# A change to a kernel

A Trainium2 kernel in raw Bass. Each change is traced through the code before it is run; then its result is given, and at the end why.

## The inputs

From the reference program:

~~~python
D_MODEL = 1024
BATCH = 1
SEQ = 256
DEPTH = 2
GRID_W = 64
CTX_LEN = 256
N_MIXERS = 4
EPS = 1e-6
ROPE_THETA = 10000.0
Q_BLOCK = 128
FNET_GROUPS = 8
FNET_GROUP_DIM = D_MODEL // FNET_GROUPS
DIFF_HEAD_DIM = 64
DIFF_HEADS = D_MODEL // (2 * DIFF_HEAD_DIM)
HGRN_EXPAND = 128
HGRN_HEADS = D_MODEL // HGRN_EXPAND
HGRN_HEAD_V = D_MODEL // HGRN_HEADS
HGRN_FORGET_DIM = HGRN_HEADS * HGRN_EXPAND
HGRN_CHUNK = 64
GQA_HEAD_DIM = 128
GQA_Q_HEADS = D_MODEL // GQA_HEAD_DIM
GQA_KV_HEADS = 2
GQA_GROUP = GQA_Q_HEADS // GQA_KV_HEADS
D_FF = -(-8 * D_MODEL // (3 * 256)) * 256
N_FNET_LAYERS = len(range(0, DEPTH, N_MIXERS))
N_DIFF_LAYERS = len(range(1, DEPTH, N_MIXERS))
N_HGRN_LAYERS = len(range(2, DEPTH, N_MIXERS))
N_GQA_LAYERS = len(range(3, DEPTH, N_MIXERS))
DEPTH_2 = 1
N_META = 16
MLA_HEADS = 8
MLA_NOPE = 128
MLA_ROPE = 64
MLA_V = 128
MLA_Q_RANK = 256
MLA_KV_RANK = 256
MLA_WIDTH = MLA_HEADS * MLA_V
ROPE_BASE = 10000.0
NA_HEADS = 16
NA_HEAD_DIM = 64
def setup_inputs(seed=0):
    out = dict(first_inputs(seed))
    for name, value in second_inputs(seed + 1).items():
        if name != "x":
            out[name + "_2"] = value
    return out
def setup_inputs(seed=0):
    import zlib
    import numpy as np
    out = dict(_drawn_inputs(seed))
    spreads = {}
    factors = {'fnet_b_out': 7.473,
     'diff_q_gain': 8.0,
     'diff_k_gain': 8.0,
     'diff_lambda': 2.975,
     'diff_subln_gain': 5.308,
     'norm_w_2': 5.962,
     'q_lat_norm_w_2': 8.0,
     'kv_lat_norm_w_2': 8.0,
     'mla_qn_w_2': 8.0,
     'mla_qpe_w_2': 8.0,
     'mla_kn_w_2': 8.0,
     'mla_kpe_w_2': 8.0,
     'na_q_norm_w_2': 8.0,
     'na_k_norm_w_2': 8.0,
     'na_meta_bias_2': 3.872}
    for name, (base, spread) in spreads.items():
        noise = np.random.default_rng([zlib.crc32(name.encode()), seed]).standard_normal(out[name].shape)
        drawn = base * np.exp(spread * noise) if base else spread * noise
        out[name] = jnp.asarray(drawn.astype(out[name].dtype))
    for name, factor in factors.items():
        out[name] = (out[name] * factor).astype(out[name].dtype)
    return out
~~~

## The kernel

This version passes the check below. Parts that the changes do not touch are left out, as marked.

~~~python
import math
from contextlib import ExitStack
import numpy as np
import concourse.bass as bass
from concourse import mybir
F32 = mybir.dt.float32
F32R = mybir.dt.float32r
ACT = mybir.ActivationFunctionType
ALU = mybir.AluOpType
AX_X = mybir.AxisListType.X
P = 128
D = 1024
KD = D // P
L = 256
LC = 256
NT = L + LC
GRID_W = 64
ROWS = L // GRID_W
# ... lines 19 to 24 left out
N_META = 16
L2 = L + N_META
MLA_HEADS, MLA_NOPE, MLA_ROPE, MLA_V, MLA_RANK = 8, 128, 64, 128, 256
NA_HEADS, NA_DIM, NA_WIN_R, NA_WIN_C = 16, 64, 8, 16
# ... lines 29 to 32 left out
AHEAD = SPLIT_SLOTS
SLAB = 2048
HALF = SLAB // 2
IN_QLAT, IN_KVLAT, IN_KPE, IN_GMLA = 0, 256, 512, 576
# ... lines 37 to 42 stand in the diff
    half = np.kron(np.eye(2), np.ones((64, 64)))
    rot = np.zeros((P, P))
    for m in range(P):
        if m % 64 < 32:
# ... lines 47 to 60 left out
    col = np.tile(np.arange(GRID_W, dtype=f32), ROWS)
    ang = np.concatenate([row[:, None] * inv, col[:, None] * inv], -1).astype(f32).T
    ang_d = np.tile(ang, (4, 1))
    inv = (f32(10000.0) ** (-(np.arange(0, MLA_ROPE, 2, dtype=f32) / f32(MLA_ROPE)))).astype(f32)
    pos = np.concatenate([np.arange(N_META, L2), np.arange(N_META)]).astype(f32)
# ... lines 66 to 71 left out
    return {
        "ident": eye, "ones": np.ones((P, P)), "half": half, "rot": rot,
        "cos_d": np.cos(ang_d), "sin_d": np.sin(ang_d), "cos_m": np.cos(ang_m), "sin_m": np.sin(ang_m),
        "mask": mask, "fold": (np.arange(P)[:, None] % 2 == np.arange(2)) & (np.arange(P)[:, None] < 4),
        "dft_g": dft_g, "cos_l": cos_l, "nsin_l": nsin_l,
    }
# ... lines 78 to 83 stand in the diff
PAR_ROWS = {"norm_gain": 4 * KD, "fnet_b": KD, "norm_w": KD, "q_lat": 2, "kv_lat": 2, "subln": 1, "dq": 1,
            "dk": 1, "qn": 1, "kn": 1, "qpe": 1, "kpe": 1, "naq": 1, "nak": 1, "lam_a": 1, "lam_b": 1,
            "c": KD, "c_ctx": KD}
PAR_AT = {}
for _name, _n in PAR_ROWS.items():
    PAR_AT[_name] = sum(PAR_ROWS[x] for x in list(PAR_ROWS)[:list(PAR_ROWS).index(_name)])
N_PAR = sum(PAR_ROWS.values())
N_ADA = 2 * 6 * KD
# ... lines 92 to 99 stand in the diff
        at += n
# ... lines 101 to 106 stand in the diff
        def sb(name, shape, dt=F32):
            return ctx.enter_context(nc.sbuf_tensor(name, shape, dt))
        def sem(name):
# ... lines 110 to 112 left out
        x_ctx = sb("x_ctx", [P, KD, LC])
        x_meta = sb("x_meta", [P, KD, N_META])
        HW = L2 + L
# ... lines 116 to 123 left out
        tab = sb("tab", [P, KEPT])
        ex = sb("ex", [P, 2, 2, 512])
# ... lines 126 to 128 left out
        t1 = sb("t1", [P, L2])
# ... lines 130 to 143 left out
        meta_b = sb("meta_b", [P, NA_HEADS * N_META])
        subg = sb("subg", [P, 1])
        T, at = {}, 0
        for name in list(TABLE_COLS)[:N_KEPT]:
            T[name] = tab[:, at:at + TABLE_COLS[name]]
            at += TABLE_COLS[name]
        def view(at, n, pattern=None, **kw):
            v = big[:, at:at + n]
            return v.rearrange(pattern, **kw) if pattern else v
        xin = view(0, 4096, "p (t d) -> p t d", t=4)
        h32 = view(4096, 4096, "p (k n) -> p k n", k=KD)
        uv = view(8192, 2048, "p (s t c) -> p s t c", s=2, t=4)
        dft_g = view(10240, 2 * P)
        cos_l = view(10240 + 2 * P, 2 * L, "p (t n) -> p t n", t=2)
        nsin_l = view(10240 + 2 * P + 2 * L, 2 * L, "p (t n) -> p t n", t=2)
        dq = view(0, 2048, "p (h n) -> p h n", h=8)
        dk = view(2048, 4096, "p (h n) -> p h n", h=8)
        dv = view(6144, 4096, "p (t e) -> p t e", t=4)
        qn = view(0, 2048, "p (h n) -> p h n", h=8)
        qp = view(2048, 2048, "p (h n) -> p h n", h=8)
        kn = view(4096, 8 * L2, "p (h n) -> p h n", h=8)
        kp = view(6272, L2)
        mv = view(6544, 3072, "p (t e) -> p t e", t=3)
        mg = view(9616, 2048, "p (h n) -> p h n", h=8)
# ... lines 168 to 178 stand in the diff
        s_rows = sem("rows_landed")
        s_tab = sem("tables_landed")
        s_xin = sem("x_landed")
# ... lines 182 to 184 left out
        used = sem("half_used")
        s_turn = sem("turned")
# ... lines 187 to 195 left out
        s_sq = sem("norm_squared")
# ... lines 197 to 213 left out
        s_as = sem("act_split")
# ... lines 215 to 220 left out
        s_ucp = sem("unit_copied")
# ... lines 222 to 245 left out
        def positive(eng, s, value):
            if type(value) is int and value <= 0:
                return
            eng.wait_ge(s, value)
        def raw_half(at):
            g, half = divmod(at, 2)
            v = raw[:, g % RAW_SLOTS, :]
            if G["ffn0_out"] <= g < G["ffn0_out"] + 11 or G["ffn1_out"] <= g < G["ffn1_out"] + 11 \
                    or g >= G["out2"]:
# ... lines 255 to 262 stand in the diff
            _, n, k = raw_half(at)
            v = which[:, at % SPLIT_SLOTS, 0:n]
            return v.rearrange("p (k n) -> p k n", k=k) if k > 1 else v
# ... lines 266 to 273 left out
        def load_slab(sp, g, at, src, k, n):
            positive(sp, split, 2 * (g - RAW_SLOTS + 1))
            sp.dma_start(raw[:, at % RAW_SLOTS, 0:k * n].rearrange("p (k n) -> p k n", k=k),
                         src.rearrange("(k p) n -> p k n", p=P)).then_inc(landed[at % RAW_SLOTS], 16)
# ... lines 278 to 291 left out
        def mod_parts(layer, n, ctx_too):
# ... lines 293 to 295 left out
            if ctx_too:
                parts.append((lambda k: x_ctx[:, k, :], L, LC, lambda k: gsc[:, layer, n, k, 1:2],
                              lambda k: ada[:, layer, sec * KD + k, 1:2]))
            return parts
        NORMS = {
# ... lines 301 to 311 left out
        BASE, SPLIT_BASE, at = {}, {}, 0
# ... lines 313 to 332 left out
        def norm_rstd(act, link, name):
            tiles, dim, parts, _, _ = NORMS[name]
# ... lines 335 to 341 left out
        def norm_round(act, name):
            tiles, _, parts, hi, _ = NORMS[name]
            for k in range(tiles):
                act.wait_ge(s_mul, BASE[name] + k + 1)
                at = 0
                for _, off, w, _, shift in parts:
                    ins = nc.scalar.activation(hi[:, k, off:off + w], nrm[:, k % 2, at:at + w], ACT.Identity,
                                               bias=shift(k) if shift else 0.0)
# ... lines 350 to 357 left out
        def norm_dve(dve, name):
            tiles, _, parts, hi, lo = NORMS[name]
            b, sb_ = BASE[name], SPLIT_BASE[name]
            dve.wait_ge(s_rstd, ORDER.index(name) + 1)
# ... lines 362 to 372 left out
            def shifted(k):
# ... lines 374 to 377 left out
                for _, off, w, _, shift in parts:
                    src = nrm[:, k % 2, at:at + w]
                    if hi is None:
                        ins = nc.vector.tensor_scalar(h32[:, k, off:off + w], src, shift(k), None, ALU.add)
                    else:
                        ins = nc.vector.scalar_tensor_tensor(
                            out=lo[:, k, off:off + w], in0=src, scalar=shift(k) if shift else 0.0,
# ... lines 385 to 392 left out
        def norm_sum(pe, name, k):
            tiles, _, parts, _, _ = NORMS[name]
            pe.wait_ge(s_sq, BASE[name] + k + 1)
            for bank, a, b in SUMS[name]:
                ins = nc.tensor.matmul(ps[:, bank, 0:b - a], T["ones"], sq[:, k % 2, a:b], start=(k == 0),
# ... lines 398 to 402 left out
        def unit(kind, q, k, col, cols, width, frees, **kw):
            return dict(kind=kind, q=q, k=k, col=col, cols=cols, w=width, frees=frees, **kw)
        def seg(dst, a, b):
            return (dst, a, b)
        DIFF_UNITS, LAT_UNITS, GATE_UNITS, MLA_UNITS, NA_UNITS = [], [], [], [], []
        for h in range(8):
            DIFF_UNITS.append(unit("head", 2 * G["diff_k"] + h, KD, 0, P, NT, 1,
                                   red="half", dim=64, gain="dk", rope=("cos_d", "sin_d", L),
                                   out=[seg(dk[:, h, L:NT], L, NT)], dst=dk[:, h, 0:L]))
        for h in range(8):
            DIFF_UNITS.append(unit("head", 2 * G["diff_q"] + h, KD, 0, P, L, 1,
                                   red="half", dim=64, gain="dq", rope=("cos_d", "sin_d", L), out=[],
                                   dst=dq[:, h, :]))
        for s in range(4):
# ... lines 417 to 446 stand in the diff
            NA_UNITS.append(unit("head", 2 * G["naq"] + m, KD, 0, P, L, 1, red="half",
                                 dim=64, gain="naq", rope=None, out=[seg(nq[:, m, :], 0, L)]))
        for m in range(8):
            NA_UNITS.append(unit("head", 2 * G["nak"] + m, KD, 0, P, L2, 1, red="half",
# ... lines 451 to 461 stand in the diff
        n_unit = n_head = n_rope = n_copy = n_mid = 0
        for phase in PHASES:
            for u in phase:
# ... lines 465 to 468 left out
                if u["kind"] == "head":
                    u["h"] = n_head
                    n_head += 1
                    if u["rope"]:
# ... lines 473 to 478 left out
        ROPED = [u for u in ALL_UNITS if u.get("rope")]
        def unit_out(u):
            bank = u["u"] % 3
            if u["kind"] == "token":
# ... lines 483 to 489 left out
        def unit_start(pe, u, first_of_half):
            if first_of_half:
                pe.wait_ge(split, u["q"] + 1)
            if u["u"] >= 3:
                v = ALL_UNITS[u["u"] - 3]
                if v["kind"] == "head":
                    pe.wait_ge(s_unrm, v["h"] + 1)
                else:
                    pe.wait_ge(s_ucp, v["c"] + 1)
        def unit_tile(u, k):
            mh, ml = (ah, al) if "src" in u else (hh, hl)
            off = u.get("src", 0)
            o = unit_out(u)
            q = u["q"]
            first, last = k == 0, k == u["k"] - 1
            if u["kind"] == "token":
                tok = slice(u["tok"], u["tok"] + u["w"])
                if u["col"] is None:
                    def cols(w):
                        return tile_of(w, q, 2, 512)[:, k, :].rearrange("p (h two e) -> p h two e", h=2,
                                                                        two=2)[:, :, 1, :]
                else:
                    def cols(w):
                        at = (q - 1) % SPLIT_SLOTS
                        return w[:, at:at + 2, k * P:(k + 1) * P]
                oo = o.rearrange("p (h e) -> p h e", h=2)
                nc.tensor.matmul(oo, mh[:, k, tok], cols(wh), start=first, stop=False)
                nc.tensor.matmul(oo, mh[:, k, tok], cols(wl), start=False, stop=False)
                ins = nc.tensor.matmul(oo, ml[:, k, tok], cols(wh), start=False, stop=last)
            elif q == 2 * G["kpe"] + 1:
                at = q - 1 + k // 4
                m = slice(off, off + u["w"])
# ... lines 522 to 528 stand in the diff
                ins = product(o, whv[:, k, c], wlv[:, k, c], mh[:, k, m], ml[:, k, m], first, last)
            if last:
                if u["frees"]:
                    ins.then_inc(used, u["frees"])
                else:
                    ins.then_inc(s_unit, 1)
        def units_pe(pe, phase, h_base=None, before=0):
            for i in range(len(phase) + 2):
                if i == 0 and h_base is not None:
                    for u in phase[:2]:
                        unit_start(pe, u, True)
                    for k in range(KD):
                        pe.wait_ge(s_h, h_base + k + 1)
                        for u in phase[:2]:
                            unit_tile(u, k)
                elif before <= i < len(phase) and (i > 1 or h_base is None):
                    unit_start(pe, phase[i], i == 0 or phase[i - 1]["q"] != phase[i]["q"])
                    for k in range(phase[i]["k"]):
                        unit_tile(phase[i], k)
                if 1 <= i <= len(phase) and phase[i - 1]["kind"] == "head":
                    u = phase[i - 1]
                    h, m = u["h"], u["cols"]
                    pe.wait_ge(s_usq, h + 1)
                    positive(pe, s_urs, h - 1)
                    nc.tensor.matmul(ps[0:m, 3 + h % 2, 0:u["w"]], T[u["red"]][0:m, 0:m],
                                     sq[0:m, h % 2, 0:u["w"]], start=True, stop=True).then_inc(s_usum, 1)
                if 2 <= i and phase[i - 2].get("rope"):
                    u = phase[i - 2]
                    m, w = u["cols"], u["rope"][2]
                    pe.wait_ge(s_unrm, u["h"] + 1)
                    positive(pe, s_urdy, u["r"] - 1)
                    nc.tensor.matmul(ps[0:m, 5 + u["r"] % 2, 0:w], T["rot"][0:m, 0:m],
                                     nrm[0:m, u["h"] % 2, 0:w], start=True, stop=True).then_inc(s_urot, 1)
        def units_act(act, link, phase):
            for i in range(len(phase) + 1):
                if i < len(phase):
                    u = phase[i]
                    unit_done(act, u)
                    if u["kind"] == "head":
# ... lines 568 to 570 left out
                    else:
                        f = ACT.Silu if u["kind"] == "silu" else ACT.Copy
                        nc.scalar.activation(u["dst"], unit_out(u), f).then_inc(s_ucp, 1)
                    if u["frees"]:
                        round_next(act, u["q"] + 1 - u["frees"], u["frees"])
                if i >= 1 and phase[i - 1]["kind"] == "head":
# ... lines 577 to 580 left out
                    link(nc.scalar.activation(rstd[0:m, 1, 0:w], ps[0:m, 3 + u["h"] % 2, 0:w], ACT.Ln,
                                              bias=eps_c[0:m, 0:1], scale=1.0 / u["dim"]))
                    nc.scalar.activation(rstd[0:m, 0, 0:w], rstd[0:m, 1, 0:w], ACT.Exp,
                                         scale=-0.5).then_inc(s_urs, 1)
        def units_dve(dve, link, phase):
            for i in range(len(phase) + 2):
# ... lines 587 to 605 left out
                if i >= 2 and phase[i - 2].get("rope"):
                    u = phase[i - 2]
                    m = u["cols"]
                    cos, sin, w = u["rope"]
# ... lines 610 to 616 left out
                    nc.vector.tensor_tensor(u["dst"], t1[0:m, 0:w], tile, ALU.add).then_inc(s_urdy, 1)
            done = [u for u in phase if u.get("rope")]
            if done:
                dve.wait_ge(s_urdy, done[-1]["r"] + 1)
        def chunk_plan(keys):
            return [(a, min(P, keys - a)) for a in range(0, keys, P)]
        ATT = {
            "diff": dict(heads=8, maps=2, keys=NT, scale=DIFF_DIM ** -0.5, pair=1),
            "mla": dict(heads=8, maps=1, keys=L2, scale=(MLA_NOPE + MLA_ROPE) ** -0.5, pair=1),
            "na": dict(heads=16, maps=1, keys=L2, scale=NA_DIM ** -0.5, pair=2),
        }
        step_base = head_base = group_base = map_base = 0
        for name, a in ATT.items():
            a.update(name=name, steps=2 * a["heads"], s0=step_base, h0=head_base, g0=group_base, m0=map_base)
            a["groups"] = a["heads"] // a["pair"]
# ... lines 632 to 635 left out
        def scores_of(a, h, t, c):
            q = slice(t * P, (t + 1) * P)
            if a["name"] == "diff":
                r = slice(64 * c, 64 * c + 64)
                return [(dq[r, h, q], dk[r, h, :])]
            if a["name"] == "mla":
                return [(qn[:, h, q], kn[:, h, :]), (qp[0:MLA_ROPE, h, q], kp[0:MLA_ROPE, :])]
            r = slice(64 * (h % 2), 64 * (h % 2) + 64)
            off = N_META if t == 0 else 0
            return [(nq[r, h // 2, q], nkx[r, h // 2, off:off + L2])]
        def chunks_of(a, t):
            if a["name"] == "na" and t == 1:
# ... lines 648 to 656 stand in the diff
            return ps[:, 6 + f % 2, 0:L]
        def att_pe(pe, a, tail=None):
            for i in range(a["steps"] + 6):
                if i < a["steps"]:
                    h, t = divmod(i, 2)
                    if i >= 2:
                        if a["name"] == "na":
# ... lines 664 to 666 left out
                    for c in range(a["maps"]):
                        pairs = scores_of(a, h, t, c)
                        for j, (w, m) in enumerate(pairs):
                            ins = nc.tensor.matmul(ps[:, score_bank(a, i, c), 0:a["keys"]], w, m,
                                                   start=(j == 0), stop=(j == len(pairs) - 1))
                    ins.then_inc(s_sc, 1)
                if i % 2 == 1 and 0 <= (i - 5) // 2 < a["heads"]:
                    h = (i - 5) // 2
                    f = h // a["pair"]
                    pe.wait_ge(s_trc, a["s0"] + 2 * h + 2)
                    if h % a["pair"] == 0:
                        positive(pe, s_on, a["g0"] + f - 1)
                    part = P // a["pair"]
                    row = h % a["pair"] * part
# ... lines 681 to 687 stand in the diff
                if 2 <= i < a["steps"] + 2:
                    j0 = i - 2
                    pe.wait_ge(s_w, a["s0"] + j0 + 1)
# ... lines 691 to 697 left out
        def sub_sum(pe, a, h):
            pe.wait_ge(s_osq, h + 1)
            nc.tensor.matmul(ps[:, 6 + h % 2, L:2 * L], T["ones"], sq[:, h % 2, 0:L], start=True,
                             stop=True).then_inc(s_osum, 1)
        def att_act(act, link, a):
            diff = a["name"] == "diff"
            for i in range(a["steps"] + 10):
                if i < a["steps"]:
                    for c in range(a["maps"]):
                        act.wait_ge(s_mx, a["s0"] + i + 1)
                        src = ex[:, i % 2, 1, 0:a["keys"]] if a["name"] == "na" else \
                            ps[:, score_bank(a, i, c), 0:a["keys"]]
                        positive(act, s_tr, a["s0"] + i - 1)
                        nc.scalar.activation(ex[:, i % 2, c, 0:a["keys"]], src, ACT.Exp,
                                             bias=nm[:, i % 2, c:c + 1],
                                             accum_out=sm[:, i % 2, c:c + 1]).then_inc(s_ex, 1)
                if 2 <= i < a["steps"] + 2:
                    j0 = i - 2
                    h, t = divmod(j0, 2)
                    act.wait_ge(s_tr, a["s0"] + j0 + 1)
                    if h >= 2:
# ... lines 719 to 728 stand in the diff
                if diff and i % 2 == 1 and 0 <= (i - 5) // 2 < a["heads"]:
                    h = (i - 5) // 2
                    act.wait_ge(s_pv, a["h0"] + h + 1)
                    positive(act, s_osum, h - 1)
                    nc.scalar.activation(sq[:, h % 2, 0:L], o_psum(a, h), ACT.Square).then_inc(s_osq, 1)
                if diff and i % 2 == 0 and 0 <= (i - 6) // 2 < a["heads"]:
# ... lines 735 to 737 left out
                    link(nc.scalar.activation(rstd[:, 1, 0:L], ps[:, 6 + h % 2, L:2 * L], ACT.Ln, bias=eps_c[:, 0:1],
# ... lines 739 to 741 left out
                f, rest = divmod(i - (8 if diff else 2 * a["pair"] + 4), 2 * a["pair"])
                if rest == 0 and 0 <= f < a["groups"]:
                    o_round(act, a, f)
        def o_out(a, f, which):
            return which[:, f, L2:L2 + L] if a["name"] == "mla" else which[:, f, 0:L]
# ... lines 747 to 753 left out
        def att_dve(dve, link, mark, a):
            diff, na = a["name"] == "diff", a["name"] == "na"
            n = a["keys"]
# ... lines 757 to 759 left out
            def weights(i, inverted):
                j = i % 2
                dve.wait_ge(v_ch, inverted)
                if diff:
# ... lines 764 to 774 left out
            for i in range(a["steps"] + 10):
                if i < a["steps"]:
                    dve.wait_ge(s_sc, a["s0"] + i + 1)
                    if na:
# ... lines 779 to 781 left out
                        nc.vector.tensor_tensor(ex[:, i % 2, 1, 0:n], ps[:, score_bank(a, i, 0), 0:n],
                                                bias[:, h % 2, off:off + n], ALU.add).then_inc(s_sb, 1)
# ... lines 784 to 806 left out
                else:
                    per = 2 * a["pair"]
                    f, rest = divmod(i - per - 3, per)
                    if rest == 0 and 0 <= f < a["groups"]:
                        dve.wait_ge(s_pv, a["h0"] + a["pair"] * (f + 1))
# ... lines 812 to 824 left out
        def outproj_pe(pe, halves, n, base, norm, first_wait, between=None, before=()):
# ... lines 826 to 850 left out
        def _(sp):
            def load(g, src, k, n):
                load_slab(sp, g, g, src, k, n)
            sp.dma_start(rows[0:N_PAR, P:2 * P], d["params"]).then_inc(s_rows, 16)
            sp.dma_start(tab[:, 0:FIRST], d["tables"][:, 0:FIRST]).then_inc(s_rows, 16)
            sp.dma_start(rows[0:N_ADA, 0:P], d["b_ada"]).then_inc(s_rows, 16)
            for s in range(24):
                if s == RAW_SLOTS:
# ... lines 859 to 861 left out
                    sp.dma_start(h32[0:N_META, 0:2, :].rearrange("p a b -> p (a b)"), d["meta_tokens_2"])\
                        .then_inc(s_xin, 16)
                load(G["ada0"] + s, d["w_ada"][0, :, s * 256:(s + 1) * 256], KD, 256)
            for m in range(0, KD, 2):
                load(FNET_OUT_Q[m] // 2, d["fnet_w_out"][0, :, m * P:(m + 2) * P], KD, 256)
                if m in (2, 4):
                    load(FNET_OUT_Q[m] // 2 + 1, d["w_ada"][1, :, (m - 2) * P:m * P], KD, 256)
            def ffn0_turn(i):
                g = G["ffn0_in"]
                for j, (w, lay, col) in enumerate(((d["ffn_w_in"], 0, i * 256), (d["w_ada"], 1, i * 512 + 512),
                                                   (d["ffn_w_in"], 0, i * 256 + D_FF),
                                                   (d["w_ada"], 1, i * 512 + 768))):
                    load_slab(sp, g + 4 * i + j, g + j, w[lay, :, bass.ds(col, 256)], KD, 256)
# ... lines 875 to 886 left out
            for g, col in ((G["diff_k"], D), (G["diff_q"], 0), (G["diff_v"], 2 * D)):
                for s in range(4):
                    load(g + s, d["diff_w_in"][0, :, col + s * 256:col + (s + 1) * 256], KD, 256)
            for s in range(4):
                load(G["diff_out"] + s, d["diff_w_out"][0, :, s * 256:(s + 1) * 256], KD, 256)
# ... lines 892 to 895 left out
            ffn1(0, 0, G["ffn1_in"])
            with sp.Fori(0, 5) as i:
                for t in range(2):
# ... lines 899 to 915 stand in the diff
                load(G["out2"] + s, d["w_out_2"][0, s * 256:(s + 1) * 256, :], 2, D)
            for t in range(2):
                sp.wait_ge(s_fo, t + 1)
# ... lines 919 to 922 left out
        def _(pool):
            pool.wait_ge(s_xin, 48)
            pool.dma_start(tab[:, FIRST:], d["tables"][:, FIRST:]).then_inc(s_tab, 16)
            pool.dma_start(big[:, 10240:10240 + FOURIER], d["fourier"]).then_inc(s_tab, 16)
            pool.dma_start(meta_b[:, :], d["meta_bias"].to_broadcast([P, NA_HEADS * N_META])
                           if False else bass.AP(tensor=d["meta_bias"].tensor, offset=0,
                                                 ap=[[0, P], [1, NA_HEADS * N_META]])).then_inc(s_metab, 16)
            pool.wait_ge(s_metab, 16)
            pool.wait_ge(s_tab, 32)
            pool.wait_ge(s_on, ATT["mla"]["g0"] + ATT["mla"]["groups"])
            flat = NA_HEADS * REL_R * REL_C
            for half in range(2):
                first = flat - 1 - (NA_HEADS - 1) * REL_R * REL_C - (NA_WIN_R - 1 - 2 - half) * REL_C \
                    - (NA_WIN_C - 1) - (RUN - 1)
                pool.dma_start(runs[64 * half:64 * half + 64, :, :],
                               bass.AP(tensor=d["rel_bias_rev"].tensor, offset=first,
                                       ap=[[1, 64], [REL_R * REL_C, NA_HEADS], [1, RUN]])).then_inc(s_runs, 16)
            pool.wait_ge(s_runs, 32)
            for h in range(NA_HEADS):
# ... lines 942 to 948 stand in the diff
                    nc.gpsimd.tensor_copy(bias[:, s, c:c + N_META], meta_b[:, h * N_META:(h + 1) * N_META])
                nc.gpsimd.tensor_tensor(
                    bias[:, s, N_META:N_META + SLOTS_R * GRID_W].rearrange("p (j c) -> p j c", j=SLOTS_R),
                    run, mask, ALU.add).then_inc(s_bias, 1)
        @block.scalar
        def _(act):
# ... lines 955 to 971 left out
            for k in range(KD):
                act.wait_ge(s_turn, 3 + k)
                nc.scalar.activation(x_ctx[:, k, :], ps[:, 2 + k % 2, 0:LC], ACT.Copy).then_inc(s_turn_a, 1)
# ... lines 975 to 1000 left out
            for m, q in enumerate(FNET_OUT_Q):
# ... lines 1002 to 1005 left out
                nc.scalar.activation(ex[:, m % 2, 0, :], ps[:, m % 4, :], ACT.Identity, scale=1.0,
                                     bias=par_of("fnet_b", m)).then_inc(s_opa, 1)
# ... lines 1008 to 1018 left out
            def act_round(layer, k, at, n, q0):
                if type(k) is not int or k >= 2:
# ... lines 1021 to 1047 left out
                for k in range(2):
                    act_round(layer, k, k, n, q0)
            def ffn0_turn(i, at):
                for j in range(8):
# ... lines 1052 to 1058 stand in the diff
                ffn0_turn(i, q)
            ffn0_turn(10, q + 80)
            ffn_out(0, G["ffn0_out"], NT, "diff")
            units_act(act, link, DIFF_UNITS)
            att_act(act, link, ATT["diff"])
# ... lines 1064 to 1072 left out
            def ffn1_turn(i, at):
                first = i * 4 + q1
                for j in range(4):
# ... lines 1076 to 1082 stand in the diff
                for t in range(2):
                    ffn1_turn(2 * i + 1 + t, q1 + 4 + 4 * t)
            for t in (9, 10):
                ffn1_turn(t, q1 + 4 * t)
            ffn_out(1, G["ffn1_out"], L, "second")
            units_act(act, link, LAT_UNITS)
            norm_act(act, link, "lat")
            units_act(act, link, GATE_UNITS)
            exp_and_ln()
            units_act(act, link, MLA_UNITS)
            att_act(act, link, ATT["mla"])
            units_act(act, link, NA_UNITS)
            exp_and_ln()
            att_act(act, link, ATT["na"])
            round_next(act, 2 * G["out2"], 16)
# ... lines 1098 to 1102 left out
        def _(dve):
# ... lines 1104 to 1118 left out
            for gain, scale in (("dq", ATT["diff"]["scale"]), ("qn", ATT["mla"]["scale"]),
                                ("qpe", ATT["mla"]["scale"]), ("naq", ATT["na"]["scale"])):
                link(nc.vector.tensor_scalar(par_of(gain), par_of(gain), scale, None, ALU.mult))
# ... lines 1122 to 1187 left out
            for m, q in enumerate(FNET_OUT_Q):
# ... lines 1189 to 1191 left out
                add_gated(ex[:, m % 2, 0, :], 0, 2, m, LC, L, x_ctx, 1).then_inc(s_x, 1)
# ... lines 1193 to 1202 left out
            def act_split(layer, k, at, n, q0):
                dve.wait_ge(s_ar, k + (layer * KF + 1))
                nc.vector.tensor_tensor(al[:, at % 2, 0:n], big[:, bass.ds(k * n, n)],
                                        ah[:, at % 2, 0:n].bitcast(F32), ALU.subtract).then_inc(s_as, 1)
            def ffn_out(layer, g0, n):
# ... lines 1208 to 1213 left out
                for k in range(2):
                    act_split(layer, k + 2, k, n, q0)
                    split_next(dve, q0 + k)
                with dve.Fori(0, 2) as i:
                    for j in range(8):
                        act_split(layer, i * 8 + (j + 4), j, n, q0)
                        split_low(dve, i * 8 + (q0 + 2 + j + AHEAD), q0 + 2 + j + AHEAD)
                for k in range(18, 20):
                    act_split(layer, k + 2, k, n, q0)
                    split_next(dve, q0 + k)
                for m in range(KD):
# ... lines 1225 to 1229 left out
                    if layer == 0:
                        ins = add_gated(ps[:, m, :], layer, 5, m, LC, L, x_ctx, 1)
# ... lines 1232 to 1235 left out
            def ffn0_turn(i, at):
                for j in range(8):
                    split_low(dve, i * 8 + (q + j + AHEAD), at + j + AHEAD)
                    if j in (4, 5):
# ... lines 1240 to 1246 stand in the diff
            ffn0_turn(0, q)
            with dve.Fori(1, 10) as i:
                ffn0_turn(i, q)
# ... lines 1250 to 1252 left out
            norm_dve(dve, "diff")
            units_dve(dve, link, DIFF_UNITS)
            att_dve(dve, link, mark, ATT["diff"])
# ... lines 1256 to 1263 left out
            def ffn1_turn(i, at):
                first = i * 4 + q1
                for j in range(4):
# ... lines 1267 to 1275 stand in the diff
                    ffn1_turn(2 * i + 1 + t, q1 + 4 + 4 * t)
            for t in (9, 10):
                ffn1_turn(t, q1 + 4 * t)
            ffn_out(1, G["ffn1_out"], L)
            dve.wait_ge(s_x, X_FFN1 + KD)
            norm_dve(dve, "second")
            units_dve(dve, link, LAT_UNITS)
            norm_dve(dve, "lat")
            units_dve(dve, link, GATE_UNITS)
            units_dve(dve, link, MLA_UNITS)
            att_dve(dve, link, mark, ATT["mla"])
            units_dve(dve, link, NA_UNITS)
            att_dve(dve, link, mark, ATT["na"])
            split_next(dve, 2 * G["out2"], 16)
# ... lines 1290 to 1294 left out
        def _(pe):
# ... lines 1296 to 1300 left out
            for c in range(2):
                ins = nc.tensor.matmul(ps[:, 3 - 2 * c, c:c + 1], T["ones"][64 * c:64 * c + 64, :],
                                       sml[64 * c:64 * c + 64, 0:1], start=True, stop=True)
            ins.then_inc(s_turn, 1)
            def ada_slab(at, half, q):
                pe.wait_ge(split, q + 2)
                for k in range(KD):
                    for w in (wh, wl):
                        ins = nc.tensor.matmul(
                            ps[0:4, 6, half * 256:(half + 1) * 256].rearrange("p (h e) -> p h e", h=2),
                            condr[:, k, :], w[:, at % SPLIT_SLOTS:at % SPLIT_SLOTS + 2, k * P:(k + 1) * P],
                            start=(k == 0 and w is wh), stop=(k == KD - 1 and w is wl))
# ... lines 1313 to 1447 left out
            def ffn0_turn(i, h_base=None):
# ... lines 1449 to 1451 left out
                if h_base is None:
# ... lines 1453 to 1460 left out
            ffn_out(0, G["ffn0_out"], NT, "diff")
            pe.wait_ge(s_x, X_FFN0 + KD)
            units_pe(pe, DIFF_UNITS, BASE["diff"])
            pe.wait_ge(s_urdy, 16)
            pe.wait_ge(s_ucp, 16)
            steps = ATT["diff"]["steps"]
# ... lines 1467 to 1469 left out
            def diff_tail(i):
                if i in (steps + 1, steps + 3):
                    pe.wait_ge(s_ex, ATT["diff"]["maps"] * steps)
                    for m in range(i - steps - 1, i - steps + 1):
                        outproj_part(pe, diff_out[m], m, range(5), L, head_split)
            att_pe(pe, ATT["diff"], diff_tail)
            outproj_pe(pe, diff_out, L, X_DIFF, "ffn1", head_split,
                       before=[(m, k) for m in range(4) for k in range(5)])
# ... lines 1478 to 1485 left out
            with pe.Fori(0, 5) as i:
                for t in range(2):
                    ffn1_turn(2 * i + 1 + t, q1 + 4 + 4 * t)
# ... lines 1489 to 1501 stand in the diff
                    pe.wait_ge(s_ex, a["m0"] + a["steps"])
                    u = NA_UNITS[i - a["steps"]]
                    unit_start(pe, u, True)
                    for k in range(KD):
                        unit_tile(u, k)
            att_pe(pe, ATT["mla"], mla_tail)
            units_pe(pe, NA_UNITS, before=3)
            pe.wait_ge(s_unrm, max(u["h"] for u in NA_UNITS if u["kind"] == "head") + 1)
            pe.wait_ge(s_ucp, NA_UNITS[-1]["c"] + 1)
            def out_half(k):
                q = 2 * G["out2"] + k
# ... lines 1513 to 1521 left out
                for t in range(2):
                    at = (L2 + t * P) if k < 8 else t * P
# ... lines 1524 to 1534 left out
            def na_tail(i):
                if i == ATT["na"]["steps"] + 1:
                    pe.wait_ge(s_ex, map_base)
                    out_half(0)
            att_pe(pe, ATT["na"], na_tail)
# ... lines 1540 to 1575 left out
~~~

## The check

Each version is built for the chip and then run in the instruction-level simulator with its race detector on. The run must end, and the outputs must be finite and agree with the reference within bounds. A version can fail by a data race, a semaphore race, a deadlock, NaN or inf, wrong values, a read of memory that it has not written, or a refusal by the build. The simulator fills memory that was never written with NaN and refuses most reads of bytes that still belong to an earlier tile. The race detector takes semaphore waits and drains, with what follows from them, as order. Queue order serves between TensorE's matmuls and transposes, except in the row-tile case below; on another engine it does not order a compute instruction's write after an earlier compute instruction's read, whatever the distance. It also counts as data races, when nothing orders them, two engines on one PSUM bank and 32-partition quadrant, reads included; two matmuls from different row tiles of one tiling mode into one bank and quadrant; and two Pool instructions in which different Q7 cores both read or both write the same 16 partitions, the cores being counted from each operand's start partition. A wait on an engine's compute instruction covers its earlier compute instructions. Most reads of SBUF or PSUM bytes last written under another tensor's name are refused, padding included.

## Change 1, to the kernel above

~~~diff
--- before.py
+++ after.py
@@ -37,6 +37,7 @@
 IN_NAQ, IN_NAK, IN_NAV, IN_GNA = 1600, 2624, 3648, 4672
 SLOTS_R = 2 * ROWS - 2
 RUN = REL_C * (SLOTS_R - 1) + GRID_W
+RUNS_AT = 6400
 BIAS_W = N_META + SLOTS_R * GRID_W + N_META
 def shape_tables():
     eye = np.eye(P)
@@ -78,6 +79,7 @@
 TABLE_COLS = {"ident": P, "ones": P, "fold": 2, "half": P, "rot": P, "cos_d": L, "sin_d": L, "cos_m": L2, "sin_m": L2,
               "mask": GRID_W, "dft_g": 2 * P, "cos_l": 2 * L, "nsin_l": 2 * L}
 N_KEPT = 10
+ROTARY_AT = sum(list(TABLE_COLS.values())[:list(TABLE_COLS).index("cos_d")])
 FIRST = 2 * P + 2
 KEPT = sum(list(TABLE_COLS.values())[:N_KEPT])
 FOURIER = 2 * P + 4 * L
@@ -92,8 +94,8 @@
 def slab_starts():
     stages = [("ada0", 24), ("fnet_out", 6), ("ffn0_in", 44), ("ffn0_out", 11),
               ("diff_k", 4), ("diff_q", 4), ("diff_v", 4), ("diff_out", 4), ("ffn1_in", 22), ("ffn1_out", 11),
-              ("lat", 2), ("kpe", 1), ("gmla", 4), ("uq", 2), ("ukv", 2),
-              ("naq", 4), ("nak", 4), ("nav", 4), ("gna", 4), ("out2", 8)]
+              ("kpe", 1), ("lat", 2), ("gmla", 4), ("mix", 8),
+              ("naq", 4), ("nak", 4), ("gna", 4), ("out2", 8)]
     at, out = 0, {}
     for name, n in stages:
         out[name] = at
@@ -101,6 +103,9 @@
     out["end"] = at
     return out
 G = slab_starts()
+NAV_G = [G["mix"] + 2 * s for s in range(4)]
+UQ_G = [G["mix"] + 1, G["mix"] + 3]
+UKV_G = [G["mix"] + 5, G["mix"] + 7]
 FNET_OUT_Q = [2 * G["fnet_out"] + m + 2 * (m >= 4) + 2 * (m >= 6) for m in range(KD)]
 def build(nc, d, out):
     with ExitStack() as ctx:
@@ -168,11 +173,20 @@
         lat32 = ex[:].rearrange("p a b c -> p (a b c)")[:, 0:2 * HW].rearrange("p (k n) -> p k n", k=2)
         nq = view(0, 2048, "p (h n) -> p h n", h=8)
         nkx = view(2048, 8 * (L2 + N_META), "p (h n) -> p h n", h=8)
-        nv = view(4352, 3072, "p (t e) -> p t e", t=3)
-        ng = view(7424, 2048, "p (h n) -> p h n", h=8)
-        runs = view(9472, NA_HEADS * RUN, "p (h n) -> p h n", h=NA_HEADS)
-        bias = view(12976, 2 * BIAS_W, "p (s n) -> p s n", s=2)
-        wT = x_ctx[:].rearrange("p k n -> p (k n)").rearrange("p (s c n) -> p s c n", s=2, c=4)
+        ng = view(4352, 2048, "p (h n) -> p h n", h=8)
+        runs = view(RUNS_AT, NA_HEADS * RUN, "p (h n) -> p h n", h=NA_HEADS)
+        bias = view(RUNS_AT + NA_HEADS * RUN, 2 * BIAS_W, "p (s n) -> p s n", s=2)
+        nv_real = view(11664, 2048, "p (t e) -> p t e", t=2)
+        assert RUNS_AT + NA_HEADS * RUN + 2 * BIAS_W <= 11664
+        x_ctx_flat = x_ctx[:].rearrange("p k n -> p (k n)")
+        wT = x_ctx_flat.rearrange("p (s c n) -> p s c n", s=2, c=4)
+        wT3 = x_ctx_flat[:, 0:6 * L].rearrange("p (s c n) -> p s c n", s=2, c=3)
+        def nv_of(t, at, n):
+            if t < 2:
+                return nv_real[:, t, at:at + n]
+            if at < 512:
+                return tab[0:N_META, ROTARY_AT + at:ROTARY_AT + at + n]
+            return x_ctx_flat[0:N_META, 6 * L + at - 512:6 * L + at - 512 + n]
         def par_of(name, k=0, n=1):
             at = N_ADA + PAR_AT[name] + k
             return par[:, at:at + n]
@@ -255,8 +269,7 @@
                 return v[:, half * D:(half + 1) * D], D, 1
             if g == G["kpe"]:
                 return v[:, half * 256:(half + 1) * 256], 256, 1
-            k, n = {G["uq"]: (2, 768), G["uq"] + 1: (2, 768), G["ukv"]: (2, 1024),
-                    G["ukv"] + 1: (2, 1024)}.get(g, (KD, 256))
+            k, n = (2, 768) if g in UQ_G else (2, 1024) if g in UKV_G else (KD, 256)
             v = v[:, 0:k * n].rearrange("p (k n) -> p k n", k=k)[:, :, half * n // 2:(half + 1) * n // 2]
             return v, k * n // 2, k
         def split_half(which, at):
@@ -417,30 +430,41 @@
             for t in range(4):
                 DIFF_UNITS.append(unit("token", 2 * (G["diff_v"] + s) + 1, KD, 0, 256, P, 2 * (t == 3), tok=t * P,
                                        dst=dv[:, t, s * 256:(s + 1) * 256]))
+        LAT_UNITS.append(unit("head", 2 * G["kpe"] + 1, KD, 0, MLA_ROPE, L2, 2, red="ones", dim=64,
+                              gain="kpe", rope=("cos_m", "sin_m", L2), out=[], dst=kp[0:MLA_ROPE, :]))
         for m in range(2):
             LAT_UNITS.append(unit("copy", 2 * G["lat"] + m, KD, 0, P, L, 1, dst=lat32[:, m, 0:L]))
         for m in range(2):
             LAT_UNITS.append(unit("copy", 2 * G["lat"] + 2 + m, KD, 0, P, L2, 1, dst=lat32[:, m, L:HW]))
-        LAT_UNITS.append(unit("head", 2 * G["kpe"] + 1, KD, 0, MLA_ROPE, L2, 2, red="ones", dim=64,
-                              gain="kpe", rope=("cos_m", "sin_m", L2), out=[], dst=kp[0:MLA_ROPE, :]))
         hd = MLA_NOPE + MLA_ROPE
-        for h in range(8):
-            q = 2 * G["uq"] + h // 2
-            MLA_UNITS.append(unit("head", q, 2, h % 2 * hd, P, L, 0, red="ones",
-                                  dim=128, gain="qn", rope=None, out=[seg(qn[:, h, :], 0, L)], src=0))
-            MLA_UNITS.append(unit("head", q, 2, h % 2 * hd + P, MLA_ROPE, L, h % 2,
-                                  red="ones", dim=64, gain="qpe", rope=("cos_m", "sin_m", L), out=[],
-                                  dst=qp[0:MLA_ROPE, h, :], src=0))
-        for h2 in range(4):
-            q = 2 * G["ukv"] + h2
-            for j in range(2):
-                h = 2 * h2 + j
-                MLA_UNITS.append(unit("head", q, 2, j * 256, P, L2, 0, red="ones",
-                                      dim=128, gain="kn", rope=None, out=[seg(kn[:, h, :], 0, L2)], src=L))
-            for t in range(3):
-                MLA_UNITS.append(unit("token", q, 2, None, 256, P if t < 2 else N_META,
-                                      int(t == 2), tok=L + t * P, src=L,
-                                      dst=mv[0:(P if t < 2 else N_META), t, h2 * 256:(h2 + 1) * 256]))
+        def query_units(h):
+            q = 2 * UQ_G[h // 4] + h // 2 % 2
+            return [unit("head", q, 2, h % 2 * hd, P, L, 0, red="ones", dim=128, gain="qn", rope=None,
+                         out=[seg(qn[:, h, :], 0, L)], src=0),
+                    unit("head", q, 2, h % 2 * hd + P, MLA_ROPE, L, h % 2, red="ones", dim=64, gain="qpe",
+                         rope=("cos_m", "sin_m", L), out=[], dst=qp[0:MLA_ROPE, h, :], src=0)]
+        def key_value_units(h2):
+            q = 2 * UKV_G[h2 // 2] + h2 % 2
+            keys = [unit("head", q, 2, j * 256, P, L2, 0, red="ones", dim=128, gain="kn", rope=None,
+                         out=[seg(kn[:, 2 * h2 + j, :], 0, L2)], src=L) for j in range(2)]
+            values = [unit("token", q, 2, None, 256, P if t < 2 else N_META, int(t == 2), tok=L + t * P, src=L,
+                           dst=mv[0:(P if t < 2 else N_META), t, h2 * 256:(h2 + 1) * 256]) for t in range(3)]
+            return keys + values
+        def na_value_units(s):
+            return [unit("token", 2 * NAV_G[s] + 1, KD, 0, 256, P if t < 2 else N_META, 2 * (t == 2), tok=t * P,
+                         dst=nv_of(t, s * 256, 256)) for t in range(3)]
+        na_v = [na_value_units(s) for s in range(4)]
+        MLA_UNITS.append(na_v[0][0])
+        for s in range(4):
+            second, third = na_v[s][1:]
+            ahead = [na_v[s + 1][0]] if s < 3 else []
+            if s < 2:
+                a = query_units(4 * s) + query_units(4 * s + 1)
+                b = query_units(4 * s + 2) + query_units(4 * s + 3)
+                MLA_UNITS += a[:1] + [second] + a[1:3] + [third] + a[3:] + b[:3] + ahead + b[3:]
+            else:
+                a, b = key_value_units(2 * s - 4), key_value_units(2 * s - 3)
+                MLA_UNITS += a[:1] + [second] + a[1:2] + [third] + a[2:] + b[:3] + ahead + b[3:]
         for m in range(8):
             GATE_UNITS.append(unit("silu", 2 * G["gmla"] + m, KD, 0, P, L, 1, dst=mg[:, m, :]))
         for m in range(8):
@@ -451,11 +475,6 @@
                                  dim=64, gain="nak", rope=None,
                                  out=[seg(nkx[:, m, 0:N_META], L, L2),
                                       seg(nkx[:, m, N_META:N_META + L2], 0, L2)]))
-        for s in range(4):
-            for t in range(3):
-                NA_UNITS.append(unit("token", 2 * (G["nav"] + s) + 1, KD, 0, 256, P if t < 2 else N_META,
-                                     2 * (t == 2), tok=t * P,
-                                     dst=nv[0:(P if t < 2 else N_META), t, s * 256:(s + 1) * 256]))
         for m in range(8):
             NA_UNITS.append(unit("silu", 2 * G["gna"] + m, KD, 0, P, L, 1, dst=ng[:, m, :]))
         PHASES = [DIFF_UNITS, LAT_UNITS, GATE_UNITS, MLA_UNITS, NA_UNITS]
@@ -522,7 +541,7 @@
                 ins = product(o, tile_of(wh, at, 4, MLA_ROPE)[:, k % 4, :],
                               tile_of(wl, at, 4, MLA_ROPE)[:, k % 4, :], mh[:, k, m], ml[:, k, m], first, last)
             else:
-                n = P if u["k"] == KD else (384 if q < 2 * G["ukv"] else 512)
+                n = P if u["k"] == KD else (384 if q // 2 in UQ_G else 512)
                 whv, wlv = tile_of(wh, q, u["k"], n), tile_of(wl, q, u["k"], n)
                 c = slice(u["col"], u["col"] + u["cols"])
                 m = slice(off, off + u["w"])
@@ -648,9 +667,12 @@
                 return [(N_META, P), (N_META + P, P), (0, N_META)]
             return chunk_plan(a["keys"])
         def values_of(a, h, j, n):
-            v = {"diff": dv, "mla": mv, "na": nv}[a["name"]]
-            w = P // a["pair"]
-            return v[0:n, j, h * w:(h + 1) * w]
+            if a["name"] == "na":
+                return nv_of(j, h * NA_DIM, NA_DIM)
+            v = dv if a["name"] == "diff" else mv
+            return v[0:n, j, h * P:(h + 1) * P]
+        def turned(a):
+            return wT if a["name"] == "diff" else wT3
         def score_bank(a, i, c):
             return (i % 2) * a["maps"] + c
         def o_psum(a, f):
@@ -681,7 +703,7 @@
                     plan = chunk_plan(a["keys"])
                     for j, (_, n) in enumerate(plan):
                         ins = nc.tensor.matmul(o_psum(a, f)[row:row + part, :], values_of(a, h, j, n),
-                                               wT[0:n, h % 2, j, :], start=(j == 0), stop=(j == len(plan) - 1))
+                                               turned(a)[0:n, h % 2, j, :], start=(j == 0), stop=(j == len(plan) - 1))
                     ins.then_inc(s_pv, 1)
                 if a["name"] == "diff" and i % 2 == 0 and 0 <= (i - 6) // 2 < a["heads"]:
                     sub_sum(pe, a, (i - 6) // 2)
@@ -719,10 +741,10 @@
                         act.wait_ge(s_pv, a["h0"] + h - 1)
                     full = [c for c in chunk_plan(a["keys"]) if c[1] == P]
                     ins = nc.scalar.activation(
-                        wT[:, h % 2, 0:len(full), t * P:(t + 1) * P],
+                        turned(a)[:, h % 2, 0:len(full), t * P:(t + 1) * P],
                         ps[:, 4 + j0 % 2, 0:len(full) * P].rearrange("p (c n) -> p c n", c=len(full)), ACT.Copy)
                     if len(full) < len(chunk_plan(a["keys"])):
-                        ins = nc.scalar.activation(wT[0:N_META, h % 2, len(full), t * P:(t + 1) * P],
+                        ins = nc.scalar.activation(turned(a)[0:N_META, h % 2, len(full), t * P:(t + 1) * P],
                                                    ps[0:N_META, 4 + j0 % 2, len(full) * P:(len(full) + 1) * P],
                                                    ACT.Copy)
                     ins.then_inc(s_trc, 1)
@@ -899,17 +921,18 @@
                     ffn1(i, 2 * i + 1 + t, G["ffn1_in"] + 2 + 2 * t)
             ffn_out_all(1, G["ffn1_out"])
             w_in = d["w_in_2"]
+            load(G["kpe"], w_in[0, :, IN_KPE:IN_KPE + MLA_ROPE], KD, MLA_ROPE)
             load(G["lat"], w_in[0, :, IN_QLAT:IN_QLAT + 256], KD, 256)
             load(G["lat"] + 1, w_in[0, :, IN_KVLAT:IN_KVLAT + 256], KD, 256)
-            load(G["kpe"], w_in[0, :, IN_KPE:IN_KPE + MLA_ROPE], KD, MLA_ROPE)
             for s in range(4):
                 load(G["gmla"] + s, w_in[0, :, IN_GMLA + s * 256:IN_GMLA + (s + 1) * 256], KD, 256)
-            for s in range(2):
-                load(G["uq"] + s, d["w_uq_2"][0, :, s * 768:(s + 1) * 768], 2, 768)
-            for s in range(2):
-                load(G["ukv"] + s, d["w_ukv_2"][0, :, s * 1024:(s + 1) * 1024], 2, 1024)
-            for g, col in ((G["naq"], IN_NAQ), (G["nak"], IN_NAK), (G["nav"], IN_NAV),
-                           (G["gna"], IN_GNA)):
+            for s in range(4):
+                load(NAV_G[s], w_in[0, :, IN_NAV + s * 256:IN_NAV + (s + 1) * 256], KD, 256)
+                if s < 2:
+                    load(UQ_G[s], d["w_uq_2"][0, :, s * 768:(s + 1) * 768], 2, 768)
+                else:
+                    load(UKV_G[s - 2], d["w_ukv_2"][0, :, (s - 2) * 1024:(s - 1) * 1024], 2, 1024)
+            for g, col in ((G["naq"], IN_NAQ), (G["nak"], IN_NAK), (G["gna"], IN_GNA)):
                 for s in range(4):
                     load(g + s, w_in[0, :, col + s * 256:col + (s + 1) * 256], KD, 256)
             for s in range(8):
@@ -942,7 +965,7 @@
                 s = h % 2
                 if h >= 2:
                     pool.wait_ge(s_sb, 2 * (h - 1))
-                at = 9472 + (NA_HEADS - 1 - h) * RUN + RUN - 1
+                at = RUNS_AT + (NA_HEADS - 1 - h) * RUN + RUN - 1
                 run = bass.AP(tensor=big, offset=at, ap=[[13824, P], [-REL_C, SLOTS_R], [-1, GRID_W]])
                 mask = bass.AP(tensor=tab, offset=sum(list(TABLE_COLS.values())[:N_KEPT - 1]), ap=[[KEPT, P], [0, SLOTS_R], [1, GRID_W]])
                 for c in (0, N_META + SLOTS_R * GRID_W):
@@ -1052,7 +1075,7 @@
                     round_half(act, i * 8 + (q + j + AHEAD), at + j + AHEAD)
                     if j < 2:
                         silu_gate(i, j, NT, 0, i * 8 + (q + j))
-                    if j == 5 and type(i) is int and i == 10:
+                    if j == 4 and type(i) is int and i == 10:
                         first_rounds(0, NT, 2 * G["ffn0_out"])
             ffn0_turn(0, q)
             with act.Fori(1, 10) as i:
@@ -1076,7 +1099,7 @@
                     round_half(act, first + (j + AHEAD), at + j + AHEAD)
                     if j < 2:
                         silu_gate(i, j, L, KF, first + j)
-                    if j == 2 and type(i) is int and i == 10:
+                    if j == 1 and type(i) is int and i == 10:
                         first_rounds(1, L, 2 * G["ffn1_out"])
             ffn1_turn(0, q1)
             with act.Fori(0, 4) as i:
@@ -1240,7 +1263,7 @@
                         up_times_gate(i, j - 4, NT, 0, i * 8 + (q + j))
                     if j == 3 and (type(i) is not int or i >= 1):
                         ada_bias(i + 12)
-                    if j == 6 and type(i) is int and i == 10:
+                    if j == 5 and type(i) is int and i == 10:
                         for k in range(2):
                             act_split(0, k, k, NT, 0)
                 ada_copy(i + 13, i * 8 + (q + 7))
@@ -1267,9 +1290,9 @@
                     split_low(dve, first + (j + AHEAD), at + j + AHEAD)
                     if j >= 2:
                         up_times_gate(i, j - 2, L, KF, first + j)
-                if type(i) is int and i == 10:
-                    for k in range(2):
-                        act_split(1, k, k, L, 0)
+                    if j == 2 and type(i) is int and i == 10:
+                        for k in range(2):
+                            act_split(1, k, k, L, 0)
             ffn1_turn(0, q1)
             with dve.Fori(0, 4) as i:
                 for t in range(2):
@@ -1489,13 +1512,16 @@
             ffn_out(1, G["ffn1_out"], L, "second")
             pe.wait_ge(s_x, X_FFN1 + KD)
             units_pe(pe, LAT_UNITS, BASE["second"])
+            unit_start(pe, GATE_UNITS[0], True)
+            for k in range(KD):
+                unit_tile(GATE_UNITS[0], k)
             norm_pe(pe, "lat")
-            units_pe(pe, GATE_UNITS)
+            units_pe(pe, GATE_UNITS, before=1)
             pe.wait_ge(s_h, BASE["lat"] + 2)
             units_pe(pe, MLA_UNITS)
             pe.wait_ge(s_urdy, ROPED[-1]["r"] + 1)
             pe.wait_ge(s_unrm, max(u["h"] for u in MLA_UNITS if u["kind"] == "head") + 1)
-            pe.wait_ge(s_ucp, MLA_UNITS[-1]["c"] + 1)
+            pe.wait_ge(s_ucp, max(u["c"] for u in MLA_UNITS if "c" in u) + 1)
             def mla_tail(i):
                 a = ATT["mla"]
                 if a["steps"] <= i < a["steps"] + 3:
~~~

### Trace

1. Hunks in diff order.
   - `RUNS_AT = 6400` and `ROTARY_AT` are new constants.
   - The slab table puts `kpe` before `lat`, and `uq`/`ukv`/`nav` become `mix` (8 slabs).
   - Views: `ng`, `runs` and `bias` move. `nv` becomes `nv_real` plus 16-row tails in `tab` and `x_ctx`. `wT3` holds three chunks.
   - `raw_half` and `unit_tile` select shapes by `UQ_G`/`UKV_G`.
   - Units: the kpe unit comes first in LAT, and the NA value units are woven into MLA_UNITS.
   - `values_of`/`turned` change the operands of PV and of the ACT copy.
   - Sync loads are reordered, and the Pool offset is changed.
   - FFN: ACT `first_rounds` and DVE `act_split` move one step earlier.
   - PE: GATE unit 0 runs before `norm_pe("lat")`, and the last `s_ucp` wait changes.

2. Slab order. Old sizes 2+1+4+2+2+4+4+4+4+8 = 35; new 1+2+4+8+4+4+4+8 = 35, so `out2` keeps its number. Sync loads `kpe, lat, lat+1, gmla`, then mix 0,1 (nav0, uq0), 2,3 (nav1, uq1), 4,5 (nav2, ukv0), 6,7 (nav3, ukv1). This is ascending, as `positive(sp, split, 2 * (g - RAW_SLOTS + 1))` needs.

3. Layout of `big` (row 13824). RUN = 31·5+64 = 219 and 16·219 = 3504, so `runs` is 6400..9904. BIAS_W = 16+384+16 = 416, so `bias` is 9904..10736. `nq` is 0..2048, `nkx` 2048..4352, `ng` 4352..6400, `nv_real` 11664..13712. None overlap in the NA phase. In the MLA phase the last view is `mg`, 9616..11664, so `nv_real` starts exactly behind it.

4. Does Pool's `runs` DMA overwrite something live? It now covers part of `kp` (6400..6544), `mv`, and part of `mg`. It waits for the last MLA `s_on`. DVE waits `s_pv` for that group first, and PE's last PV matmul follows all score matmuls; the Trainium skill states that matmuls complete in program order. The old `runs` at 9472 already lay over the end of `mv` and all of `mg`. `ng` over `kn`/`kp` is written by ACT after a PE unit of the NA phase, also behind all scores. The index `at = RUNS_AT + (NA_HEADS - 1 - h) * RUN + RUN - 1` walks down 155+63 = 218 words, to the run's first word. Closed.

5. Value tails. s=0,1 give `at` 0 and 256, in `tab` columns 514..1026. ROTARY_AT = 128+128+2+128+128 = 514, and `cos_d`+`sin_d` are 512 columns. Of the printed units only DIFF units name these. `cos_m` starts at 1026 and `mask` later still. DVE's last read precedes, through `s_urdy`/`s_unrm` waited by PE, the PE unit that ACT waits for. s=2,3 give `x_ctx_flat` columns 1536..2048. `wT3` ends at 6·256 = 1536. The diff attention's `wT` reads of that part are PE matmuls from before these units. Reading: `nv_of(j, h*64, 64)` takes h=0..7 from `tab` and 8..15 from `x_ctx`, same tensor names as written. 256-wide and 64-wide pieces never cross 512.

6. `wT3` with c=3: 272 keys give chunks 128, 128, 16. ACT writes 0:2 and index 2, and PE reads j=0..2. Diff has four chunks and keeps `wT`. For NA t=1 the chunk order ends with the meta tokens, which are token rows 256..272 and so j=2. Shapes agree: lhsT [16, 64] against [16, 256].

7. Is release in half order? Name mix halves m0..m15. For s=0 PE runs nav0t0(m0,m1), qn0(m2), nav0t1, qpe0, qn1, nav0t2 (frees 2), qpe1 (frees m2), qn2, qpe2, qn3 (m3), nav1t0, qpe3 (frees m3). Next come qn4 (m6), nav1t1, ..., nav1t2 (frees m4,m5), qpe5 (frees m6), ..., qpe7 (frees m7). For s=2: kn0 (m10), nav2t1, kn1, nav2t2 (frees m8,m9), three tokens (the last frees m10), kn2, kn3, one token, nav3t0, two tokens (the last frees m11). s=3 is the same with m12..m15. The count on `used` always rises in q order, so `round_next(act, u["q"] + 1 - u["frees"], u["frees"])` names the right halves.

8. Deadlock over split slots? The static slot indices of the loops stepping by 8 need SPLIT_SLOTS to divide 8, and three live halves need at least 4. With 4, nav1t0 needs m4,m5, which refill the slots of m0,m1, freed at nav0t2. qn4 needs m6, refilled after qpe1. kn0 needs m10 after m6, and nav3t0 needs m12,m13 after m8,m9. All releases are earlier in PE order. The pair slice starts at an even slot. Closed for 4 and for 8.

9. Banks and norm slots. `unit_start` waits for unit u-3 by kind, so mixed kinds are handled. Is `nrm[h % 2]` rewritten before a rope has used it? Token units only widen the distance: rope is at DVE step p+2, head h+2 sits at p+2 or later, and PE's `rot` runs two steps after its unit. MLA_UNITS grows from 36 to 48, so NA_UNITS[0] goes from u=81 to 93, both bank 0. The last three MLA units are still tokens, so `mla_tail` waits `s_ucp` on them, already met.

10. kpe first. The joint start covers kpe (u=32, bank 2) and lat0 (u=33, bank 0). At k=7 kpe frees 2, then lat0 frees 1, in order. The kpe sum is at i=1 and rot at i=2; DVE ends the phase with the `s_urdy` wait, so `nrm` is free for the lat norm. `lat32` is in `ex`, untouched by kpe.

11. GATE unit 0 (u=37, bank 1) waits for LAT[2]'s copy and its split, which refills the half freed by lat0 when there are 4 slots. Nothing in it needs the lat norm, so no cycle forms. `before=1` skips it once. It reads `hh`/`hl`, while the units with `src` read `ah`/`al`. Could `norm_pe("lat")` use bank 1? `SUMS` is left out. In the old order the lat sums could follow unit 36 of bank 0 before its head was normalised, which suggests other banks but does not settle it.

12. NA values read `hh`/`hl` columns 0..272 in the MLA phase; `o_out` for MLA writes from L2=272 and later. Token t=2 reads 256..272, the meta columns. Both weight halves are ready after `split >= q+1`.

13. FFN moves. In FFN0, ACT does `first_rounds` after rounding j=4 and before rounding j=5; DVE's `act_split` follows the split of j=5. In FFN1, 1 then 2, the same lead. DVE's wait on `s_ar` is served before the round it already needed. Sources k=0,1 were finished in turn 0; turn 10 writes k=20,21. Buffer guards inside `first_rounds` are left out, but only a one-step shift occurs.

14. The last `s_ucp` wait takes the maximum `c`, the final token. NA's PV reads come after the later `NA_UNITS[-1]["c"] + 1` wait, covering all value copies.

15. Weighing: no printed line gives a fault. The riskiest new access is the value tail in `x_ctx` beside the turned weights, closed by `x_ctx_flat[:, 0:6 * L]` ending at 1536. The residual risk is the unseen `SUMS` banks against GATE unit 0 in bank 1. The forecast is a pass.

Verdict before the run: it passes the check (chance of passing: 82 in 100).

### Result

The version failed with a data race.

~~~text
RaceCondition: Single-core race (core 0)
READ(ex) without proper synchronization with prior op WRITE(ex) which is Activation instruction #688, but this READ is only synchronized with Activation instructions through #685.
Prior Instruction I-2185 : ACT Activation wait:S[half_used]>=273 out=[dt.float32@ex_set+256:[[2048, 128], [1, 272]]] in=[dt.float32@ps_set+1024:[[4096, 128], [1, 272]], 0, 1, 0] func=ActivationFunctionType.Copy  update:S[unit_copied]++1
Current Instruction I-2195 : ACT Activation out=[dt.float32@sq_set+256:[[1056, 128], [1, 272]]] in=[dt.float32@ex_set+256:[[2048, 128], [1, 272]], 0, 1, 0] func=ActivationFunctionType.Square  update:S[norm_squared]++1
~~~

## Trying a fix

The message names two Activation instructions. #688 (I-2185) copies bank 2 into `ex` from column 256, width 272: this is `lat32[:, 0, L:HW]`, the first key-value copy of LAT_UNITS. I-2195, a Square likely issued by the norm of "lat", reads those columns, but ACT is synchronised only through #685. ACT's own order does not make its write visible to its later read. Formerly the kpe head closed `LAT_UNITS`; its `link(nc.scalar.activation(...))` came after all four copies and likely waited for them. The change appends that unit first, so its link runs at i=1, after only one copy. A repair can make ACT wait for the last copy before the norm. `s_ucp` counts exactly these copies, and one wait between the phases covers all four, keeping kpe first.

~~~diff
--- before.py
+++ after.py
@@ -1110,4 +1110,5 @@
             ffn_out(1, G["ffn1_out"], L, "second")
             units_act(act, link, LAT_UNITS)
+            act.wait_ge(s_ucp, LAT_UNITS[-1]["c"] + 1)
             norm_act(act, link, "lat")
             units_act(act, link, GATE_UNITS)
~~~

`LAT_UNITS[-1]` is now a copy unit, so it has a `c`, and its `s_ucp` increment is issued by ACT before the wait; no deadlock follows. Later increments come after the wait on the same engine. DVE's reads follow ACT through `s_rstd`. The wait adds no storage. What remains is what the first fault may hide: the left-out `SUMS` banks beside GATE unit 0 in bank 1, and the value tails and moved views, whose traced orders look closed. Chance of passing: 80 in 100.

The patched version passed the check.

The run confirms that one wait on the last latent copy gives the missing order; the patched version was not run on a chip. It cures the fault and keeps all of the change. It gives up only that the first square may start beside the last copy. "`s_ucp` counts exactly these copies" is false: `unit_out(u), f).then_inc(s_ucp, 1)` counts every unit that is not a head, so the wait asks for 20, the 16 diff tokens included. What the old link waited for was guessed at left-out lines.

## Why change 1 failed

The check's rule decides: semaphore waits and drains make order, and ACT's own queue does not supply it for this read after write. Before the change, the closing kpe head's trip through PE and back gave ACT that order.

For a chip the matter is unclear: the Trainium skill measures stale same-engine reads, ScalarE included, for consecutive instructions, and here other ACT work likely lies between.

The trace in hindsight. Step 10 stopped short, though what it stated holds. It said "`lat32` is in `ex`, untouched by kpe" and checked banks, `nrm` and the order of release, but never asked what ordered ACT's copies before ACT's norm reads.

In the passing kernel the kpe square, whose own line in `units_act` is left out, was by the order of the units issued after the four copies, and PE ran the sum behind `pe.wait_ge(s_usq, h + 1)`. PE then raised `s_usum`, and ACT's `Ln` reads that sum. Its wait is not printed, but the read needs one, and such a wait also covered the copies.

`units_act(act, link, LAT_UNITS)` next to `norm_act(act, link, "lat")` showed the new neighbours: the phase now ends in plain copies. The `s_ucp` waits printed in the code are PE's, none of them ACT's.

Step 15's "no printed line gives a fault" and its choice of the `x_ctx` tail as the riskiest access were therefore wrong. Its leftover worry, `SUMS` against bank 1, was not the fault, and the patched version passed with it unchanged. Step 11 also misread the old order: kpe has a rope, so `units_pe` waited `pe.wait_ge(s_unrm, u["h"] + 1)` for unit 36 before it returned, and the lat sums could not come before that head was normalised. The old order therefore gave no hint about the banks in `SUMS`.

To carry over. When a change reorders units so that a phase no longer ends in one with a cross-engine round trip, check every same-engine read of that phase's outputs for a semaphore wait or a drain that covers the last write of the bytes it reads. The removed round trip may have been the only one.
